# A change to a kernel

A Trainium2 kernel in Tile. Each change is traced through the code before it is run; then its result is given, and at the end why.

## The inputs

From the reference program:

~~~python
D_MODEL = 1024
BATCH = 1
SEQ = 256
DEPTH = 2
CHUNK = 64
DN_HEADS = 8
DN_DK = 128
DN_DV = 128
DN_WIDTH = DN_HEADS * DN_DK
CONV_K = 4
SA_HEADS = 8
SA_HD = 128
SA_WIDTH = SA_HEADS * SA_HD
IDX_HEADS = 8
IDX_HD = 64
TOPK_MAX = 256
Q_BLOCK = 128
XA_HEADS = 4
XA_HD = 256
XA_WIDTH = XA_HEADS * XA_HD
N_MEM = 256
ROPE_THETA = 500000.0
ROPE_DIV = 4
D_FF = ((8 * D_MODEL // 3 + 255) // 256) * 256
N_BRANCH = 3
NORM_EPS = 1e-6
IN_SIZES = (DN_WIDTH, DN_WIDTH, DN_HEADS * DN_DV, DN_HEADS * DN_DV, DN_HEADS, DN_HEADS,
            SA_WIDTH, SA_WIDTH, SA_WIDTH, IDX_HEADS * IDX_HD, IDX_HD, IDX_HEADS,
            XA_WIDTH, N_BRANCH * D_MODEL)
N_IN = sum(IN_SIZES)
GRID_W = 64
CTX_LEN = 256
N_EVEN = (DEPTH + 1) // 2
N_ODD = DEPTH // 2
N_MOD = 6
EPS = 1e-6
ROPE_BASE = 10000.0
POOL_WINDOWS = (2, 4, 8, 16)
POOL_GROUP = D_MODEL // 16
POOL_WIDTH = POOL_GROUP * len(POOL_WINDOWS)
DIFF_HEAD_DIM = 64
DIFF_V_DIM = 2 * DIFF_HEAD_DIM
MLA_HEADS = D_MODEL // 128
def setup_inputs(seed=0):
    out = dict(first_inputs(seed))
    for name, value in second_inputs(seed + 1).items():
        if name != "x":
            out[name + "_2"] = value
    return out
def setup_inputs(seed=0):
    import zlib
    import numpy as np
    out = dict(_drawn_inputs(seed))
    spreads = {}
    factors = {'norm_mem': 5.749,
     'dn_norm': 3.416,
     'mod_b_2': 2.856,
     'pool_scale_2': 2.674,
     'q_norm_g_2': 5.73,
     'kv_norm_g_2': 4.273}
    for name, (base, spread) in spreads.items():
        noise = np.random.default_rng([zlib.crc32(name.encode()), seed]).standard_normal(out[name].shape)
        drawn = base * np.exp(spread * noise) if base else spread * noise
        out[name] = __import__('jax').numpy.asarray(drawn.astype(out[name].dtype))
    for name, factor in factors.items():
        out[name] = (out[name] * factor).astype(out[name].dtype)
    return out
~~~

## The kernel

This version passes the check below. Parts that the changes do not touch are left out, as marked.

~~~python
import math
from contextlib import ExitStack, contextmanager
import numpy as np
import concourse.bass as bass
import concourse.tile as tile
from concourse import mybir
F32 = mybir.dt.float32
F32R = mybir.dt.float32r
I32 = mybir.dt.int32
AF = mybir.ActivationFunctionType
OP = mybir.AluOpType
AX = mybir.AxisListType
PSUM = bass.MemoryType.PSUM
P = 128
# ... lines 15 to 19 left out
FF = 2816
# ... lines 21 to 28 left out
CST_SECOND = ["trif", "slot", "axcos", "axsin", "invcnt", "half"]
def _constants():
    i = np.arange(P)
    f = np.float32
    same = (i[:, None] // 64) == (i[None, :] // 64)
# ... lines 34 to 40 left out
    for s in (1, 2, 4, 8, 16, 32):
        pair = (i[:, None] // (2 * s)) == (i[None, :] // (2 * s))
        c[f"lev{s}"] = (pair & ((i[None, :] // s) % 2 == 1) & ((i[:, None] // s) % 2 == 0)).astype(f)
# ... lines 44 to 52 left out
    c["slot"] = np.tile(i.astype(f)[None], (P, 1))
# ... lines 54 to 59 left out
    ct = np.concatenate([cos[0], cos[0], cos[1], cos[1]], axis=1)
    st = np.concatenate([-sin[0], sin[0], -sin[1], sin[1]], axis=1)
# ... lines 62 to 64 left out
    for g, w in enumerate((2, 4, 8, 16)):
        n = np.clip(t + w // 2, 0, S) - np.clip(t - w // 2, 0, S)
        cnt[(g % 2) * 64:(g % 2) * 64 + 64, g // 2] = (1.0 / n).astype(f)
    c["invcnt"] = cnt.reshape(P, 2 * S)
    half = np.zeros((P, 2), f)
    half[:64, 0] = 1.0
    half[64:, 1] = 1.0
    c["half"] = half
    off, table, parts = 0, {}, []
    for k in CST_ALL + CST_FIRST + CST_SECOND:
        table[k] = (off, c[k].shape[1])
        parts.append(c[k])
        off += c[k].shape[1]
    return table, np.ascontiguousarray(np.concatenate(parts, axis=1).astype(f))
CST_AT, CST = _constants()
class Acts:
    def __init__(self, n=256):
# ... lines 82 to 87 stand in the diff
        s = slice(j * 256, (j + 1) * 256)
        for k in self.hi_at:
            X.hi_at[k], X.lo_at[k] = self.hi_at[k][:, s], self.lo_at[k][:, s]
        return X
    def hi(self, k):
        return self.hi_at[k]
    def lo(self, k):
        return self.lo_at[k]
    def put(self, i, hi, lo):
        for b in range(2):
            s = slice(b * 256, (b + 1) * 256)
            self.hi_at[2 * i + b], self.lo_at[2 * i + b] = hi[:, s], lo[:, s]
def halves(ap):
# ... lines 101 to 107 left out
def spread(col, n, m):
    return col[:, :, None].to_broadcast([P, n, m])
class Kernel:
# ... lines 111 to 122 left out
    BUFS = {"x": 4, "c": 4, "h": 8, "u": 16, "o": 12, "d": 22, "w": 5, "e": 4}
    PS_BUFS = {"mm": 4, "pa": 3, "md": 1}
    def __init__(self, ctx, tc, I, out, dbg=None):
        self.ctx, self.tc, self.nc, self.I, self.out, self.dbg = ctx, tc, tc.nc, I, out, dbg
# ... lines 127 to 129 left out
        self.wp = e(tc.tile_pool(name="wts", bufs=1))
        self.up = e(tc.tile_pool(name="uni", bufs=1))
# ... lines 132 to 139 left out
    def nm(self, s):
        self.n += 1
        return f"{s}_{self.n}"
    def U(self, tag, dt=F32):
        return self.up.tile([P, 512], dt, name=self.nm(tag), tag=tag, bufs=self.BUFS[tag])
    def tmp(self, tag, shape, dt=F32, bufs=2):
        return self.sp.tile(shape, dt, name=self.nm(tag), tag=tag, bufs=bufs)
    def one(self, name, shape, dt=F32):
        return self.fp.tile(shape, dt, name=name, tag=name)
    def ps(self, tag):
        return self.pp.tile([P, 512], F32, name=self.nm(tag), tag=tag, bufs=self.PS_BUFS[tag])
    def mm(self, out, lhsT, rhs, start, stop):
        self.nc.tensor.matmul(out, lhsT, rhs, start=start, stop=stop, skip_group_check=True)
    def tr(self, out, in_, start=True, stop=True):
        n = in_.shape[0]
        self.nc.tensor.matmul(out, in_, self.c["ident"][:n, :n], start=start, stop=stop,
                              is_transpose=True, skip_group_check=True)
    def tt(self, out, a, b, op):
        self.nc.vector.tensor_tensor(out, a, b, op=op)
    def ts(self, out, a, s1, s2=None, op0=OP.mult, op1=None):
        if op1 is None:
            self.nc.vector.tensor_scalar(out, a, s1, None, op0=op0)
        else:
            self.nc.vector.tensor_scalar(out, a, s1, s2, op0=op0, op1=op1)
    def stt(self, out, a, s, b, op0, op1, accum=None):
        self.nc.vector.scalar_tensor_tensor(out, a, s, b, op0=op0, op1=op1, accum_out=accum)
    def act(self, out, in_, func, bias=0.0, scale=1.0, accum=None):
        kw = {}
        if accum is not None:
            kw["accum_out"] = accum
        self.nc.scalar.activation(out, in_, func, bias=bias, scale=scale, **kw)
    def fill(self, n):
        drip, self.drip = self.drip, 0
        for _ in range(n):
# ... lines 174 to 177 left out
    def later(self, n):
        at = self.tc.cur_priority
        self.tc.cur_priority = at + n
        yield
        self.tc.cur_priority = at
    @contextmanager
    def along(self, steps, rate):
        kept = self.todo, self.drip, self.owed, self.cap
        self.todo, self.drip, self.owed, self.cap = steps, rate, 0, 99
        yield
        self.todo, self.drip, self.owed, self.cap = kept
        for _ in steps:
# ... lines 190 to 198 left out
    def split(self, hi, lo, src):
        self.nc.scalar.copy(hi, src)
        self.tt(lo, src, hi.bitcast(F32), OP.subtract)
    def pairs(self, units, tag, low=None):
        X = Acts()
        for i, x in enumerate(units):
# ... lines 205 to 208 left out
    def rsqrt(self, v, n):
        i = self.tmp("rs_i", [P, 16], I32)[:, :n]
        self.nc.vector.tensor_scalar(i, v.bitcast(I32), 1, None, op0=OP.logical_shift_right)
        yi = self.tmp("rs_y", [P, 16], I32)[:, :n]
        self.ts(yi, i, -1.0, float(0x5F3759DF), OP.mult, OP.add)
        y = yi.bitcast(F32)
        for _ in range(3):
# ... lines 216 to 224 left out
    def load_consts(self, pool, key, names):
        o = CST_AT[names[0]][0]
        n = sum(CST_AT[k][1] for k in names)
        t = pool.tile([P, n], F32, name=f"cst_{key}", tag=f"cst_{key}")
# ... lines 229 to 232 left out
    def load_vectors(self, pool, key, vecs):
        at, r = {}, 0
        rows = []
        for names, ap in vecs:
            names = [names] if isinstance(names, str) else names
            n = ap.shape[0]
            for i, name in enumerate(names):
                at[name] = r + i * n // len(names)
            rows.append((r, n, ap))
            r += n
        cols = pool.tile([P, r], F32, name=f"vec_{key}", tag=f"vec_{key}")
        for g in range(0, r, P):
            ge = min(r, g + P)
            rt = self.U("e")[:, 0:P]
            for (o, n, ap) in rows:
# ... lines 248 to 250 left out
            pt = self.ps("pa")
            self.tr(pt[:, :ge - g], rt[:ge - g, :])
            self.nc.vector.tensor_copy(cols[:, g:ge], pt[:, :ge - g])
        return lambda name, k=0, n=1: cols[:, at[name] + k:at[name] + k + n]
    def granules(self, w, KC, segs):
        nc = self.nc
        segs = [(w,) + sg if len(sg) == 2 else sg for sg in segs]
        cw = sum(sg[2] for sg in segs)
        step, sub = max(1, self.GRAN // cw), max(1, self.SUB // cw)
        for k0 in range(0, KC, step):
            nk = min(step, KC - k0)
            raw = self.wp.tile([P, nk, cw], F32, name=self.nm("raw"), tag="raw", bufs=self.W_BUFS[0])
            o = 0
            for (ws, c0, n) in segs:
                nc.sync.dma_start(raw[:, :, o:o + n],
                                  ws[k0 * P:(k0 + nk) * P, c0:c0 + n].rearrange("(k p) n -> p k n", p=P))
                o += n
            for s0 in range(0, nk, sub):
                ns = min(sub, nk - s0)
                part = raw[:, s0:s0 + ns]
                h = self.wp.tile([P, ns, cw], F32R, name=self.nm("wh"), tag="wh", bufs=self.W_BUFS[1])
                l = self.wp.tile([P, ns, cw], F32R, name=self.nm("wl"), tag="wl", bufs=self.W_BUFS[2])
                with self.tc.high_priority(self.AHEAD):
                    nc.scalar.copy(h, part)
                    self.tt(l, part, h.bitcast(F32), OP.subtract)
                yield k0 + s0, ns, h, l
# ... lines 277 to 280 left out
    def lin_fm(self, w, KC, X, segs, evict):
        N = X.n
        nf = sum(sg[-1] for sg in segs) // P
        pb = 512 // N
        nb = nf // pb
        tags = ["mm"] * nb
        if N == 512:
            self.flip = not self.flip
            if self.flip:
                tags = ["pa", "pa", "pa", "md"][:nb]
        ps = [self.ps(t) for t in tags]
        for k0, nk, h, l in self.granules(w, KC, segs):
            for kk in range(nk):
                k = k0 + kk
                xh, xl = X.hi(k), X.lo(k)
                for f in range(nf):
                    b, q = divmod(f, pb)
                    o = ps[b][:, q * N:(q + 1) * N]
                    fs = slice(f * P, f * P + P)
                    self.mm(o, h[:, kk, fs], xh, k == 0 and q == 0, False)
                    self.mm(o, l[:, kk, fs], xh, False, False)
                    self.mm(o, h[:, kk, fs], xl, False, k == KC - 1 and q == pb - 1)
        for b in range(nb):
            evict(b, ps[b])
# ... lines 305 to 311 stand in the diff
            for kk in range(nk):
# ... lines 313 to 321 stand in the diff
            if k0 + nk < KC:
                yield True
        for i, t in enumerate(toks):
            evict(t, ps[i])
        yield True
    def inv_rms(self, units, width):
        ps = self.ps("pa")
        acc = self.U("w")
        self.act(acc, units[0], AF.Square)
        for x in units[1:]:
            sq = self.U("w")
            self.act(sq, x, AF.Square)
            self.tt(acc, acc, sq, OP.add)
# ... lines 335 to 343 left out
        rb = self.ps("pa")
# ... lines 345 to 350 left out
    def norm_plain(self, units, gain):
        rb = self.inv_rms_rows(units, D)
        for i, x in enumerate(units):
            for b, h in enumerate(halves(x)):
                self.stt(h, h, gain(2 * i + b), rb[:, 0:256], OP.mult, OP.mult)
    def norm(self, units, gain, tag):
        rb = self.inv_rms_rows(units, D)
        X = Acts()
        for i, x in enumerate(units):
            hf = self.U("w")
            for b, (d, h) in enumerate(zip(halves(hf), halves(x))):
# ... lines 362 to 366 left out
    def norm_late(self, units, gain, tag):
        X = Acts()
        for i, x in enumerate(units):
            hi, lo = self.U(tag, F32R), self.U(tag, F32R)
            for b in range(2):
                h = halves(hi)[b]
                self.act(h, halves(x)[b], AF.Copy, scale=gain(2 * i + b))
                self.stt(halves(lo)[b], halves(x)[b], gain(2 * i + b), h.bitcast(F32), OP.mult, OP.subtract)
            X.put(i, hi, lo)
        rb = self.inv_rms_rows(units, D)
        X.inv = self.tmp("inv", [P, 256], bufs=1)
# ... lines 378 to 386 left out
    def to_fm(self, raws, tag):
        units = [self.U(tag) for _ in range(4)]
        for t in range(2):
            for hf in range(2):
                pt = self.ps("pa")
                for b in range(4):
                    self.tr(pt[:, b * P:(b + 1) * P], raws[t, hf][:, b * P:(b + 1) * P], b == 0, b == 3)
                for i in range(2):
                    dst = units[hf * 2 + i].rearrange("p (b t) -> p b t", b=2)[:, :, t * P:(t + 1) * P]
                    src = heads(pt[:, i * 256:(i + 1) * 256], 2)
                    if i:
                        self.nc.scalar.copy(dst, src)
                    else:
                        self.nc.vector.tensor_copy(dst, src)
# ... lines 401 to 403 left out
    def residual(self, w, KC, X, x):
        for c in range(2):
            def ev(b, ps, c=c):
                self.tt(x[c * 2 + b], x[c * 2 + b], ps, OP.add)
            self.lin_fm(w, KC, X, [(c * 512, 512)], ev)
    def swiglu_in(self, gate, up, X, tag, c0=0, c1=FF // 256, alone=0):
        A = Acts(X.n)
        nu = X.n // 256
        def finish(c, b, g, u, out):
            th, t2 = self.U("e"), self.U("e")
            if X.inv is not None:
                inv = X.inv[:, None, :].to_broadcast([P, 2, 256])
# ... lines 416 to 418 left out
            self.act(th, g, AF.Tanh, scale=0.5)
            self.stt(th, th, 1.0, g, OP.add, OP.mult)
            if X.inv is not None:
                self.tt(heads(th, 2), heads(th, 2), inv, OP.mult)
            self.tt(t2, th, u, OP.mult)
            hi, lo = out
            self.act(hi, t2, AF.Copy, scale=0.5)
            self.stt(lo, t2, 0.5, hi.bitcast(F32), OP.mult, OP.subtract)
        segs_of = lambda c: [(gate[0], gate[1] + c * 256, 256), (up[0], up[1] + c * 256, 256)]
        pairs = {}
        if nu == 2:
            for c in range(c0, c1):
                pairs[c] = [[self.U(tag, F32R) for _ in range(2)] for _ in range(2)]
                for b in range(2):
                    k = (c - c0) * 2 + b
                    A.hi_at[k], A.lo_at[k] = pairs[c][b]
        for j in (1, 0):
            for c in range(c0, c0 + alone):
                got = []
                def ev(b, ps, got=got, j=j, c=c):
                    got.append(ps)
# ... lines 440 to 443 left out
                self.lin_fm(None, KD, X.part(j), segs_of(c), ev)
        for c in range(c0 + alone, c1):
            segs = segs_of(c)
            got = []
            def ev(b, ps, c=c):
                got.append(ps)
                if b < nu:
                    return
                if nu == 1:
                    out = self.U(tag, F32R), self.U(tag, F32R)
                    A.put(c - c0, *out)
# ... lines 455 to 457 left out
            self.lin_fm(None, KD, X, segs, ev)
        return A
    def finish_half(self, g, u, q, out):
        e = self.U("e")
        th, t2 = halves(e)
        g, u = halves(g)[q], halves(u)[q]
        hi, lo = out
        self.act(th, g, AF.Tanh, scale=0.5)
        self.stt(th, th, 1.0, g, OP.add, OP.mult)
        self.tt(t2, th, u, OP.mult)
        self.act(hi, t2, AF.Copy, scale=0.5)
        self.stt(lo, t2, 0.5, hi.bitcast(F32), OP.mult, OP.subtract)
    def first_block(self):
        nc, I = self.nc, self.I
# ... lines 472 to 482 left out
            self.fp = es.enter_context(self.tc.tile_pool(name="first", bufs=1))
# ... lines 484 to 496 left out
    def layer(self, l, x, X, mem):
        I = self.I
        W = I["w_in"][l]
# ... lines 500 to 517 left out
        U = self.dsa_proj(l, X, W)
        oxa, odn = self.pairs(oxa, "d"), self.pairs(odn, "d", "o")
        at = self.tc.cur_priority
# ... lines 521 to 529 left out
        X = self.norm_late(x, lambda k: self.vec(f"ffn{l}", k), "h")
        A = self.swiglu_in((I["w_ffn_in"][l], 0), (I["w_ffn_in"][l], FF), X, "d")
# ... lines 532 to 539 left out
        X = self.norm(x, lambda k: self.vec(f"mix{l + 1}", k), "h") if l + 1 < DEPTH else None
        return X, mem
    def rope_tables(self):
        nc = self.nc
        pi = self.fp.tile([P, 2], I32, name="pos_i", tag="pos_i")
        src = self.I["positions"][0]
# ... lines 546 to 548 left out
        room = self.U("w")
        at = [0]
        def col():
# ... lines 552 to 594 left out
    def dn_setup(self, l, X, W):
        nc, I = self.nc, self.I
        ba = self.tmp("ba", [P, 2, 16])
        self.sq = {}
        def ev(t, ps):
# ... lines 600 to 609 left out
        room = self.U("w")
# ... lines 611 to 629 left out
        ps = self.ps("pa")
# ... lines 631 to 646 left out
    def dn_gate(self, l, hg, X, W):
        def ev(t, ps):
            th = self.U("e")
# ... lines 650 to 654 left out
    def dn_project(self, l, hg, X, W, steps):
        nc = self.nc
        self.kvq = {}
        for which in (1, 2, 0):
            units = []
            def ev(b, ps, which=which, units=units):
# ... lines 661 to 668 left out
                th = self.U("e")
# ... lines 670 to 676 left out
        ps = self.ps("pa")
        n = 0
        for a, name in enumerate("kq"):
            for b, x in enumerate(self.kvq[name]):
                sq = self.U("w")
                self.act(sq, x, AF.Square)
                for q in range(2):
                    for t in range(2):
                        col = a * 8 + t * 4 + b * 2 + q
# ... lines 686 to 692 left out
    def dn_solve(self, l, hg):
# ... lines 694 to 700 left out
        for t in range(2):
            g = {"rq": rkq[:, 8 + t * 4:12 + t * 4]}
            def src(x, h):
                return blk(x, h)[:, t * P:(t + 1) * P]
            pt = self.ps("pa")
# ... lines 706 to 709 left out
            pt = self.ps("pa")
# ... lines 711 to 714 left out
            pt = self.ps("pa")
# ... lines 716 to 719 left out
            gb = self.ps("pa")
# ... lines 721 to 737 left out
            gb2 = self.ps("pa")
# ... lines 739 to 745 left out
            pa = self.ps("pa")
# ... lines 747 to 750 left out
            pg = self.ps("pa")
# ... lines 752 to 759 left out
            pt = self.ps("pa")
# ... lines 761 to 770 left out
                px = self.ps("pa")
# ... lines 772 to 775 left out
                pu = self.ps("pa")
# ... lines 777 to 779 left out
                    pt = self.ps("pa")
# ... lines 781 to 787 left out
    def dn_scan(self, l, hg, grp, odn):
# ... lines 789 to 794 left out
        for t in range(2):
# ... lines 796 to 805 left out
            pw = self.ps("pa")
# ... lines 807 to 810 left out
            pv = self.ps("pa")
            for h in range(4):
                self.mm(pv[:, S4[h]], g["U"][:, S4[h]], g["vb"][:, S4[h]], h == 0, False)
            po = self.ps("pa")
# ... lines 815 to 826 left out
                    psn = self.ps("pa")
# ... lines 828 to 834 left out
            junk = d()
# ... lines 836 to 848 left out
            pt = self.ps("pa")
# ... lines 850 to 857 left out
    def rope(self, x1, x2, cos, sin, shape):
        n = math.prod(shape[1:])
        room = self.U("w")
# ... lines 861 to 871 left out
        U = {}
# ... lines 873 to 902 left out
            pt = self.ps("pa")
# ... lines 904 to 907 left out
            pt = self.ps("pa")
# ... lines 909 to 918 left out
                ps = self.ps("pa")
# ... lines 920 to 944 left out
    def dsa_attn(self, l, U, sel):
        nc = self.nc
        osa = []
        scale = 128 ** -0.5
        parts = ((0, slice(0, 128)), (1, slice(128, 384)))
# ... lines 950 to 958 left out
                    pt = self.ps("pa")
# ... lines 960 to 967 left out
                po = self.ps("pa")
# ... lines 969 to 971 left out
                    ps = self.ps("pa")
# ... lines 973 to 987 left out
                    pt = self.ps("pa")
# ... lines 989 to 1004 left out
    def mem_kv(self, l, Xm, mk, mv):
        nc = self.nc
        Wm = self.I["w_mem_kv"][l]
        for cc in range(2):
            def ev(b, ps):
# ... lines 1010 to 1014 left out
        for cc in range(2):
            def ev(t, ps, cc=cc):
# ... lines 1017 to 1020 left out
    def mem_attn(self, l, X, W, kv):
# ... lines 1022 to 1024 left out
        for cc in range(2):
            def ev(b, ps):
# ... lines 1027 to 1031 left out
        scale = 256 ** -0.5
        for h in range(4):
# ... lines 1034 to 1056 left out
            for dh in range(2):
                col = h * 256 + dh * P
# ... lines 1059 to 1066 left out
    def merge(self, l, X, W, n, br, o):
        I = self.I
# ... lines 1069 to 1074 left out
        gates = {}
        for cc in range(2):
            def ev(b, ps, cc=cc):
# ... lines 1078 to 1082 left out
        for cc in range(2):
            def ev(b, ps, cc=cc):
# ... lines 1085 to 1099 left out
    def modulation(self):
        nc, I = self.nc, self.I
        self.mods = []
        c2 = self.cond("c", 0, 16)
        th = self.tmp("cth", [P, 16], bufs=1)
        self.act(th, c2, AF.Tanh, scale=0.5)
# ... lines 1106 to 1108 left out
        for g in range(2):
            hi = cT[:, :, 2 * g:2 * g + 1]
            src = th[:, g * 8:g * 8 + 8].rearrange("p (k o) -> p k o", o=1)
            nc.scalar.copy(hi, src)
            self.tt(cT[:, :, 2 * g + 1:2 * g + 2], src, hi.bitcast(F32), OP.subtract)
        for i in range(DEPTH):
# ... lines 1115 to 1117 left out
            for ch in range(12):
# ... lines 1119 to 1126 left out
                row = self.U("e")
# ... lines 1128 to 1131 left out
                pair = ps[:, 0:16].rearrange("p (b o s) -> p b o s", b=4, o=2)
# ... lines 1133 to 1143 left out
    def norm_mod(self, i, which, units, j, tag, whole=False, r=None):
# ... lines 1145 to 1149 left out
        X, out = Acts(), []
# ... lines 1151 to 1168 left out
    def gated_residual(self, i, which, w, KC, X, units, j):
        self.need(i, which * 6 + 5)
        mod = self.mods[i][0]
        gate = lambda k, j: mod[:, which * 24 + 16 + k, j:j + 1]
        for c in range(2):
            def ev(b, ps, c=c):
# ... lines 1175 to 1180 left out
        X = Acts(512)
# ... lines 1182 to 1207 left out
    def second_block(self, x):
        nc, I = self.nc, self.I
        lat = x
        with ExitStack() as es:
            self.fp = es.enter_context(self.tc.tile_pool(name="second", bufs=1))
# ... lines 1213 to 1242 left out
            parts = ((0, 4), (4, 7), (7, 11))
            rows = lambda a, b: (wd[a * 256:b * 256], (b - a) * 2)
            A = [None] * 3
# ... lines 1246 to 1264 left out
                pt = self.ps("pa")
# ... lines 1266 to 1274 left out
        nc, I = self.nc, self.I
# ... lines 1276 to 1294 left out
    def even_proj(self, j, X, M, tag):
        nc = self.nc
        W = self.I["even_w_in_2"][0]
        qk = {}
        for cc in (4, 5, 0, 2, 1, 3):
            def ev(t, ps, cc=cc):
# ... lines 1301 to 1313 left out
                pt = self.ps("pa")
# ... lines 1315 to 1326 left out
    def pool_branch(self, W, X, M, tag):
        nc = self.nc
        def ev(_, ps):
            L = 272
            hi, lo = self.U(tag, F32R), self.U(tag, F32R)
            pp = self.ps("pa")
            for b in range(2):
# ... lines 1334 to 1342 left out
                pair = (s2, s4)
                if b == 1:
                    s8 = step(s4, 4, 268, 2, 2)
                    s16 = step(s8, 8, 264, 4, 4)
                    pair = (s8, s16)
# ... lines 1348 to 1361 left out
    def even_attn(self, j, M, tag):
        nc = self.nc
        scale = 64 ** -0.5
        streams = (1,) if j else (0, 1)
        k0, nk = (256, 256) if j else (0, 512)
        ns = nk // P
        vt = [(st, t) for st in streams for t in range(2)]
        for hp in range(3):
            po = self.ps("pa")
# ... lines 1371 to 1378 left out
                        ps = self.ps("mm")
# ... lines 1380 to 1392 left out
                    pt = self.ps("pa")
# ... lines 1394 to 1403 left out
            junk = self.U("w")
# ... lines 1405 to 1414 left out
            pt = self.ps("pa")
# ... lines 1416 to 1422 left out
    def odd_layer(self, lat, X):
        nc, I, c = self.nc, self.I, self.c
        W = I["odd_w_in_2"][0]
        def scaled(ps, n, tag):
            ss = self.tmp("ess", [P, 4])[:, 0:1]
            junk = self.U("w")
# ... lines 1429 to 1435 left out
        def ev(t, ps):
# ... lines 1437 to 1458 left out
            pt = self.ps("pa")
# ... lines 1460 to 1471 left out
            pt = self.ps("pa")
# ... lines 1473 to 1481 left out
            pt = self.ps("pa")
# ... lines 1483 to 1488 left out
        for cc in range(4):
            qt = {}
            def ev(t, ps):
# ... lines 1492 to 1496 left out
            pt, pr = self.ps("pa"), self.ps("pa")
# ... lines 1498 to 1510 left out
        for hp in range(4):
            pk = [self.ps("mm") for _ in range(2)]
            pv = [self.ps("mm") for _ in range(2)]
            for k0, nk, h, l in self.granules(I["w_ukv_2"][0], 2, [(hp * 512, 512)]):
                for kk in range(nk):
                    k = k0 + kk
                    for a in range(2):
                        fs = slice(a * 256, a * 256 + P)
                        self.mm(pk[a], h[:, kk, fs], KV.hi(k), k == 0, False)
                        self.mm(pk[a], l[:, kk, fs], KV.hi(k), False, False)
                        self.mm(pk[a], h[:, kk, fs], KV.lo(k), False, k == 1)
                    hv, lv = (heads(x[:, kk], 2)[:, :, P:] for x in (h, l))
                    for t in range(4):
                        o = heads(halves(pv[t // 2])[t % 2], 2)
                        s = slice(t * P, (t + 1) * P)
# ... lines 1526 to 1528 left out
            kT.append([self.U("d") for _ in range(2)])
            vv.append([self.U("d") for _ in range(2)])
            for a in range(2):
                nc.scalar.copy(kT[hp][a], pk[a])
                nc.vector.tensor_copy(vv[hp][a], pv[a])
        self.moe_setup()
        scale = 192 ** -0.5
        O = Acts()
        for hp in range(4):
            po = self.ps("md")
            for a in range(2):
                for t in range(2):
                    s = slice(a * 256 + t * P, a * 256 + (t + 1) * P)
                    ps = self.ps("mm")
# ... lines 1543 to 1545 left out
                    nc.vector.tensor_reduce(out=mx, in_=ps, op=OP.max, axis=AX.X)
                    self.ts(mx, mx, -scale)
                    sm = self.tmp("esm", [P, 2], bufs=6)[:, 0:1]
                    p = self.U("u")
                    self.act(p, ps, AF.Exp, bias=mx, scale=scale, accum=sm)
                    nc.vector.reciprocal(sm, sm)
                    self.ts(p, p, sm)
                    pt = self.ps("pa")
                    for n in range(4):
                        self.tr(pt[:, n * P:(n + 1) * P], p[:, n * P:(n + 1) * P], n == 0, n == 3)
                    pT = self.U("w")
                    nc.scalar.copy(pT, pt)
# ... lines 1558 to 1566 left out
        self.dump("lato", [((i,), t) for i, t in enumerate(lat)])
        self.moe(lat)
    def moe_setup(self):
        nc, I, c = self.nc, self.I, self.c
        one = self.one
        rw = one("rw", [P, 8, 8])
# ... lines 1573 to 1575 left out
        shift = mod[:, 24:32, 0:1].to_broadcast([P, 8, 8])
        rws = one("rws", [P, 8, 8])
        self.tt(rws, rw, shift, OP.mult)
        rsum = one("rsum", [P, 8])
        nc.vector.tensor_reduce(out=rsum, in_=rws.rearrange("p k e -> p e k"), op=OP.add, axis=AX.X)
        rwg = one("rwg", [P, 8, 8])
        self.tt(rwg, rw, gains[1][:, :, 0:1].to_broadcast([P, 8, 8]), OP.mult)
        bias = one("rbias", [P, 8])
        ps = self.ps("pa")
        self.mm(ps[:, 0:8], c["ones"], rsum, True, True)
        nc.vector.tensor_copy(bias, ps[:, 0:8])
        shr = [self.U("u") for _ in range(2)]
        for hf in range(2):
# ... lines 1589 to 1591 left out
            ps = self.ps("pa")
            self.mm(ps, c["ones"], dg, True, True)
            nc.scalar.copy(shr[hf], ps)
        self.router = rwg, bias, shr
    def moe(self, lat):
        nc, I, c = self.nc, self.I, self.c
        one = self.one
        rwg, bias, shr = self.router
        gains = self.mods[1][1]
        with self.tc.high_priority(self.ROUTE):
            r = self.inv_rms(lat, D)
            ps = self.ps("pa")
# ... lines 1604 to 1606 left out
            nc.scalar.copy(raw, ps[0:8, 0:256])
            ps = self.ps("pa")
            for t in range(2):
                self.tr(ps[:, t * 8:t * 8 + 8], raw[:, t * P:(t + 1) * P], t == 0, t == 1)
            rows = {}
            for hf in range(2):
                ys = [self.U("u") for _ in range(2)]
                for i, y in enumerate(ys):
                    for b in range(2):
                        k = hf * 4 + i * 2 + b
                        self.act(halves(y)[b], blk(lat, k), AF.Copy, scale=gains[1][:, k, 0:1])
                for t in range(2):
                    pt = rows[t, hf] = self.ps("mm")
                    for b in range(4):
                        self.tr(pt[:, b * P:(b + 1) * P], blk(ys, b)[:, t * P:(t + 1) * P], b == 0, b == 3)
            lgs = one("lgs", [P, 2, 8])
            for t in range(2):
                self.stt(lgs[:, t], ps[:, t * 8:t * 8 + 8], r[:, t:t + 1], bias, OP.mult, OP.add)
            sel = one("sel", [P, 2, 8])
            wt = one("wt", [P, 2, 8])
            for t in range(2):
                lg = lgs[:, t]
                mx = self.tmp("emx", [P, 2], bufs=6)[:, 0:1]
                nc.vector.tensor_reduce(out=mx, in_=lg, op=OP.max, axis=AX.X)
# ... lines 1631 to 1633 left out
                self.act(pr, lg, AF.Exp, bias=mx, accum=sm)
# ... lines 1635 to 1638 left out
                top = self.tmp("top", [P, 8])
                nc.gpsimd.memset(top, -5.0)
                nc.vector.tensor_copy(top[:, 0:2], m8[:, 0:2])
                rep = self.tmp("rep", [P, 8])
                nc.vector.match_replace(rep, top, pr, -1.0)
# ... lines 1644 to 1648 left out
            pp = self.ps("pa")
            self.mm(pp[:, 0:16], c["trif"], sel.rearrange("p t e -> p (t e)"), True, False)
            self.mm(pp[:, 8:16], c["ones"], sel[:, 0], False, True)
            pos = one("pos", [P, 2, 8])
            self.tt(pos.rearrange("p t e -> p (t e)"), pp[:, 0:16], sel.rearrange("p t e -> p (t e)"), OP.mult)
            self.ts(pos, pos, -1.0, None, OP.add)
            cnt = self.ps("pa")
            for t in range(2):
                self.mm(cnt[:, 0:8], c["ones"], sel[:, t], t == 0, t == 1)
            th, tl = {}, {}
            for t, hf in rows:
                y = self.U("w")
                self.stt(y, rows[t, hf], r[:, t:t + 1], shr[hf], OP.mult, OP.add)
                hi, lo = self.U("o", F32R), self.U("o", F32R)
                self.split(hi, lo, y)
                th[t, hf], tl[t, hf] = hi, lo
            def slots(cols):
                n = P * len(cols)
                G = []
                for t in range(2):
                    g = self.U("c", F32R)[:, 0:n]
                    for q, col in enumerate(cols):
                        self.ts(g[:, q * P:(q + 1) * P], c["slot"], col[0][t], None, OP.is_equal)
# ... lines 1672 to 1677 stand in the diff
        nc.vector.tensor_copy(tab[:, 2:4], wt)
        nc.vector.tensor_copy(tab[:, 4], cnt[:, 0:8])
# ... lines 1680 to 1715 stand in the diff
            e = nc.values_load(infoi[0:1, col:col + 1], engines=(mybir.EngineType.SP,), min_val=0, max_val=7)
            return [I[w][0, bass.ds(e, 1)].rearrange("o k n -> (o k) n") for w in names]
        def cols(j):
            return [tab[:, t, j:j + 1] for t in range(2)], [tab[:, 2 + t, j:j + 1] for t in range(2)]
        second = one("second", [P, 2])
# ... lines 1721 to 1727 stand in the diff
        self.AHEAD = ahead
        self.cap = 99
        self.todo = most_chosen()
# ... lines 1731 to 1772 stand in the diff
            pass
    def expert_steps(self, lat, W, tiles, spans, tag):
        nc = self.nc
        gate2 = lambda k: self.mods[1][0][:, 40 + k, 0:1]
        rows = [(xs, q) for xs, q, _, _ in tiles]
        ws, GT = [], []
        for _, _, G, wts in tiles:
            pw = self.ps("pa")
            for t in range(2):
                self.mm(pw[:, 0:1], G[t].bitcast(F32), wts[t], t == 0, t == 1)
            w = self.tmp("ws", [P, 1], bufs=4)
            nc.vector.tensor_copy(w, pw[:, 0:1])
            ws.append(w)
            pt = self.ps("pa")
            for t in range(2):
                self.tr(pt[:, t * P:(t + 1) * P], G[t].bitcast(F32), t == 0, t == 1)
            g = self.U(tag, F32R)[:, 0:256]
            nc.scalar.copy(g, pt[:, 0:256])
            GT.append(g)
        yield True
        for j0, j1 in spans:
            A = [Acts(P) for _ in tiles]
            for j in range(j0, j1):
# ... lines 1796 to 1820 stand in the diff
            down = W[2][j0 * 512:min(j1 * 512, FF), :]
            for cc in range(2):
                parts = []
                def ev(_, ps, cc=cc, parts=parts):
                    hi, lo = self.U("h", F32R), self.U("h", F32R)
                    w = ws[len(parts)][:, 0:1]
                    self.act(hi, ps, AF.Copy, scale=w)
                    self.stt(lo, ps, w, hi.bitcast(F32), OP.mult, OP.subtract)
                    parts.append((hi, lo))
                    if len(parts) < len(tiles):
                        return
                    ops = [(p, g) for pair, g in zip(parts, GT) for p in pair]
                    for b in range(2):
                        po = self.ps("pa")
                        for q in range(2):
                            fs = slice((b * 2 + q) * P, (b * 2 + q + 1) * P)
                            for n, (p, g) in enumerate(ops):
                                self.mm(halves(po)[q], p[:, fs], g, q == 0 and n == 0, q == 1 and n == len(ops) - 1)
                        for q in range(2):
# ... lines 1840 to 1846 stand in the diff
    k.second_block(k.first_block())
_INS = ['x', 'mem', 'positions', 'norm_mix', 'norm_mem', 'w_in', 'b_gate', 'conv_w', 'a_log', 'dt_bias', 'dn_norm',
        'w_mem_kv', 'w_branch', 'w_out', 'norm_ffn', 'w_ffn_in', 'w_ffn_out', 'norm_final', 'c_2', 'ctx_2', 'c_ctx_2',
        'norm1_g_2', 'norm2_g_2', 'mod_w_2', 'mod_b_2', 'even_w_in_2', 'pool_w_2', 'pool_scale_2', 'lambda_q1_2',
        'lambda_k1_2', 'lambda_q2_2', 'lambda_k2_2', 'even_w_out_2', 'ffn_w_gate_2', 'ffn_w_up_2', 'ffn_w_down_2',
        'odd_w_in_2', 'q_norm_g_2', 'kv_norm_g_2', 'w_uq_2', 'w_ukv_2', 'odd_w_out_2', 'router_w_2', 'moe_w_gate_2',
        'moe_w_up_2', 'moe_w_down_2', 'final_norm_g_2']
def kernel(**inputs):
    import concourse.bacc as _bacc
    from concourse.bass_utils import run_bass_kernel_spmd as _run
    nc = _bacc.Bacc("TRN2", target_bir_lowering=False, num_devices=1)
    arrays, args = {}, {}
    for name, a in [(n, inputs[n]) for n in _INS] + [("cst", CST)]:
        a = np.ascontiguousarray(a)
        arrays[f"in_{name}_dram"] = a
        args[name] = nc.dram_tensor(f"in_{name}_dram", a.shape, mybir.dt.from_np(a.dtype), kind="ExternalInput").ap()
# ... lines 1863 to 1867 left out
~~~

## The check

Each version is built for the chip and then run in the instruction-level simulator with its race detector on. The run must end, and the outputs must be finite and agree with the reference within bounds. A version can fail by a data race, a semaphore race, a deadlock, NaN or inf, wrong values, a read of memory that it has not written, or a refusal by the build. The simulator fills memory that was never written with NaN and refuses most reads of bytes that still belong to an earlier tile. Tile gives a tile its slot at its first write; tiles of one tag take their slots in the order in which the code first writes them, while other ready work may be reordered; a deadlock over slots is found when the kernel is built.

## Change 1, to the kernel above

~~~diff
--- before.py
+++ after.py
@@ -82,6 +82,7 @@
         self.n = n
         self.hi_at = {}
         self.lo_at = {}
+        self.both_at = {}
         self.inv = None
     def part(self, j):
         X = Acts()
@@ -305,7 +306,7 @@
     def lin_tm(self, w, KC, X, toks, segs, evict):
         for _ in self.steps_tm(w, KC, X, toks, segs, evict):
             pass
-    def steps_tm(self, w, KC, X, toks, segs, evict, k1=0):
+    def steps_tm(self, w, KC, X, toks, segs, evict):
         cw = sum(sg[-1] for sg in segs)
         ps = [self.ps("mm") for _ in toks]
         for k0, nk, h, l in self.granules(w, KC, segs):
@@ -313,9 +314,13 @@
                 k = k0 + kk
                 for i, t in enumerate(toks):
                     A, t = t if X is None else (X, t)
-                    xh = A.hi(k1 + k)[:, t * P:(t + 1) * P]
-                    xl = A.lo(k1 + k)[:, t * P:(t + 1) * P]
                     o = ps[i][:, :cw]
+                    if A.both_at:
+                        self.mm(o, A.both_at[k], h[:, kk], k == 0, False)
+                        self.mm(o, A.both_at[k], l[:, kk], False, k == KC - 1)
+                        continue
+                    xh = A.hi(k)[:, t * P:(t + 1) * P]
+                    xl = A.lo(k)[:, t * P:(t + 1) * P]
                     self.mm(o, xh, h[:, kk], k == 0, False)
                     self.mm(o, xh, l[:, kk], False, False)
                     self.mm(o, xl, h[:, kk], False, k == KC - 1)
@@ -1672,6 +1677,26 @@
                     G.append(g)
                 xs = self.gather(th, tl, G, n)
                 return [(xs, q, [g[:, q * P:(q + 1) * P] for g in G], col[1]) for q, col in enumerate(cols)]
+            def slots64(col):
+                G = []
+                for t in range(2):
+                    g = self.U("c", F32R)[:, 0:P]
+                    for q in range(2):
+                        self.ts(g[:, q * 64:(q + 1) * 64], c["slot"][:, 0:64], col[0][t], None, OP.is_equal)
+                    G.append(g)
+                xs = Acts(64)
+                for i in range(2):
+                    ps = self.ps("pa")
+                    for b in range(4):
+                        for q, parts in enumerate((th, tl)):
+                            for t in range(2):
+                                self.mm(ps[:, b * P + q * 64:b * P + (q + 1) * 64], parts[t, i][:, b * P:(b + 1) * P],
+                                        G[t][:, 0:64], b == 0 and q == 0 and t == 0, b == 3 and q == 1 and t == 1)
+                    y = self.U("u", F32R)
+                    nc.scalar.copy(y, ps)
+                    for b in range(4):
+                        xs.both_at[4 * i + b] = y[:, b * P:(b + 1) * P]
+                return xs, 0, G, col[1]
             zero = slots([([pos[:, t, 0:1] for t in range(2)], [wt[:, t, 0:1] for t in range(2)])])
         tab = one("tab", [P, 6, 8])
         nc.vector.tensor_copy(tab[:, 0:2], pos)
@@ -1680,36 +1705,42 @@
         nc.vector.tensor_copy(tab[:, 5], c["slot"][:, 0:8])
         self.dump("pos", [((), tab[:, 0:2])])
         self.dump("wt", [((), wt)])
-        key = one("key", [P, 8])
-        nc.gpsimd.memset(key, -1.0)
-        self.stt(key[:, 1:8], tab[:, 4, 1:8], 8.0, tab[:, 5, 1:8], OP.mult, OP.subtract)
-        big = one("big", [P, 1])
-        nc.vector.tensor_reduce(out=big, in_=key, op=OP.max, axis=AX.X)
-        top1 = one("top1", [P, 8])
-        self.ts(top1, key, big, None, OP.is_equal)
-        hot1 = top1[:, None, :].to_broadcast([P, 6, 8])
-        swap = one("swap", [P, 6, 8])
-        first = one("first", [P, 6])
-        self.tt(swap, tab, hot1, OP.mult)
-        nc.vector.tensor_reduce(out=first, in_=swap, op=OP.add, axis=AX.X)
-        self.tt(swap, tab[:, :, 1:2].to_broadcast([P, 6, 8]), tab, OP.subtract)
-        self.tt(swap, swap, hot1, OP.mult)
-        self.tt(tab, tab, swap, OP.add)
-        nc.vector.tensor_copy(tab[:, :, 1], first)
+        def exchange(key, j, name):
+            big = one(f"big{name}", [P, 1])
+            nc.vector.tensor_reduce(out=big, in_=key, op=OP.max, axis=AX.X)
+            top1 = one(f"top{name}", [P, 8])
+            self.ts(top1, key, big, None, OP.is_equal)
+            hot1 = top1[:, None, :].to_broadcast([P, 6, 8])
+            swap = one(f"swap{name}", [P, 6, 8])
+            first = one(f"first{name}", [P, 6])
+            self.tt(swap, tab, hot1, OP.mult)
+            nc.vector.tensor_reduce(out=first, in_=swap, op=OP.add, axis=AX.X)
+            self.tt(swap, tab[:, :, j:j + 1].to_broadcast([P, 6, 8]), tab, OP.subtract)
+            self.tt(swap, swap, hot1, OP.mult)
+            self.tt(tab, tab, swap, OP.add)
+            nc.vector.tensor_copy(tab[:, :, j], first)
+        key = one("key", [P, 2, 8])
+        nc.gpsimd.memset(key, -1e6)
+        self.stt(key[:, 0, 1:8], tab[:, 4, 1:8], 8.0, tab[:, 5, 1:8], OP.mult, OP.subtract)
+        exchange(key[:, 0], 1, "a")
+        self.stt(key[:, 1, 2:8], tab[:, 4, 2:8], -8.0, tab[:, 5, 2:8], OP.mult, OP.subtract)
+        exchange(key[:, 1], 7, "b")
+        room = one("room", [P, 8])
+        for j, n in ((slice(0, 8), P), (slice(1, 2), 192), (slice(7, 8), 64)):
+            nc.gpsimd.memset(room[:, j], float(n))
         over = one("over", [P, 8])
-        self.ts(over, tab[:, 4], float(P), None, OP.is_gt)
-        nc.gpsimd.memset(over[:, 1:2], 0.0)
+        self.tt(over, tab[:, 4], room, OP.is_gt)
         rank = one("rank", [P, 8])
         nc.vector.tensor_tensor_scan(rank, c["ones"][:, 0:8], over, 0.0, op0=OP.mult, op1=OP.add)
-        hot = one("hot", [P, 2, 8])
-        info = one("info", [P, 11])
+        hot = one("hot", [P, 3, 8])
+        info = one("info", [P, 12])
         nc.vector.tensor_copy(info[:, 0:8], tab[:, 5])
         nc.vector.tensor_copy(info[:, 8:9], rank[:, 7:8])
-        for q in range(2):
+        for q in range(3):
             junk = self.tmp("jk", [P, 8])
             self.stt(hot[:, q], rank, float(q + 1), over, OP.is_equal, OP.mult)
             self.stt(junk, hot[:, q], 1.0, tab[:, 5], OP.mult, OP.mult, accum=info[:, q + 9:q + 10])
-        infoi = one("infoi", [P, 11], I32)
+        infoi = one("infoi", [P, 12], I32)
         nc.vector.tensor_copy(infoi, info)
         names = ("moe_w_gate_2", "moe_w_up_2", "moe_w_down_2")
         def weights(col):
@@ -1721,7 +1752,7 @@
         self.ts(second, tab[:, 0:2, 1], -float(P), None, OP.add)
         def most_chosen():
             w = weights(1)
-            tiles = slots([cols(1), ([second[:, t:t + 1] for t in range(2)], cols(1)[1])])
+            tiles = slots([cols(1)]) + [slots64(([second[:, t:t + 1] for t in range(2)], cols(1)[1]))]
             yield from self.expert_steps(lat, w, tiles, ((0, 2), (2, 4), (4, 6)), "w")
         ahead, self.AHEAD = self.AHEAD, 0
         self.need(1, 11)
@@ -1731,42 +1762,43 @@
         self.drip, self.owed = self.HOT
         self.expert(lat, [I[w][0, 0] for w in names], zero)
         for j in (2, 4, 6):
-            for q, tile_ in enumerate(slots([cols(j), cols(j + 1)])):
+            pair = slots([cols(j), cols(j + 1)]) if j < 6 else slots([cols(6)]) + [slots64(cols(7))]
+            for q, tile_ in enumerate(pair):
                 self.expert(lat, weights(j + q), [tile_])
         self.drip = 0
         for _ in self.todo:
             pass
-        n_over = nc.values_load(infoi[0:1, 8:9], min_val=0, max_val=2)
+        n_over = nc.values_load(infoi[0:1, 8:9], min_val=0, max_val=3)
         def more(r):
-            if r == 2:
+            if r == 3:
                 return
             with self.tc.If(n_over > r):
-                mine = one("mine", [P, 4])
-                for q in range(4):
+                mine = one(f"mine{r}", [P, 5])
+                for q, row in enumerate([tab[:, q] for q in range(4)] + [room]):
                     junk = self.tmp("jk", [P, 8])
-                    self.stt(junk, hot[:, r], 1.0, tab[:, q], OP.mult, OP.mult, accum=mine[:, q:q + 1])
-                self.ts(mine[:, 0:2], mine[:, 0:2], -float(P), None, OP.add)
+                    self.stt(junk, hot[:, r], 1.0, row, OP.mult, OP.mult, accum=mine[:, q:q + 1])
+                self.tt(mine[:, 0:2], mine[:, 0:2], mine[:, 4:5].to_broadcast([P, 2]), OP.subtract)
                 col = [mine[:, t:t + 1] for t in range(2)], [mine[:, 2 + t:3 + t] for t in range(2)]
                 self.expert(lat, weights(9 + r), slots([col]))
                 more(r + 1)
         more(0)
     def gather(self, th, tl, G, n):
         xs = Acts(n)
-        for i in range(4):
+        nb = 512 // n
+        for i in range(0, 8, nb):
             tiles = []
             for parts in (th, tl):
                 ps = self.ps("pa")
                 y = self.U("u", F32R)
-                for q in range(2):
-                    k = 2 * i + q
+                for q in range(nb):
+                    k = i + q
                     for t in range(2):
                         self.mm(ps[:, q * n:(q + 1) * n], parts[t, k // 4][:, (k % 4) * P:(k % 4 + 1) * P], G[t],
-                                q == 0 and t == 0, q == 1 and t == 1)
-                self.nc.scalar.copy(y[:, :2 * n], ps[:, :2 * n])
+                                q == 0 and t == 0, q == nb - 1 and t == 1)
+                self.nc.scalar.copy(y, ps)
                 tiles.append(y)
-            for q in range(2):
-                k = 2 * i + q
-                xs.hi_at[k], xs.lo_at[k] = (y[:, q * n:(q + 1) * n] for y in tiles)
+            for q in range(nb):
+                xs.hi_at[i + q], xs.lo_at[i + q] = (y[:, q * n:(q + 1) * n] for y in tiles)
         return xs
     def expert(self, lat, W, tiles):
         for _ in self.expert_steps(lat, W, tiles, ((0, 6),), "e"):
@@ -1796,25 +1828,42 @@
                 n = min(512, FF - j * 512)
                 k0 = (j - j0) * 4
                 gates = []
-                def gate(_, ps, n=n, gates=gates):
-                    s = self.U(tag)[:, :n]
-                    self.act(s, ps[:, :n], AF.Tanh, scale=0.5)
-                    self.stt(s, s, 1.0, ps[:, :n], OP.add, OP.mult)
+                def whole(t, ps, n=n):
+                    if not t[0].both_at:
+                        return ps[:, :n]
+                    s = self.U(tag)[0:64, :n]
+                    nc.scalar.copy(s, ps[64:128, :n])
+                    self.tt(s, s, ps[0:64, :n], OP.add)
+                    return s
+                def gate(t, ps, n=n, gates=gates, whole=whole):
+                    g = whole(t, ps)
+                    s = self.U(tag)[0:g.shape[0], :n]
+                    self.act(s, g, AF.Tanh, scale=0.5)
+                    self.stt(s, s, 1.0, g, OP.add, OP.mult)
                     gates.append(s)
-                def up(t, ps, n=n, gates=gates, k0=k0):
+                def up(t, ps, n=n, gates=gates, k0=k0, whole=whole):
                     s = gates.pop(0)
-                    self.tt(s, s, ps[:, :n], OP.mult)
+                    self.tt(s, s, whole(t, ps), OP.mult)
                     pt = self.ps("pa")
-                    for b in range(n // P):
-                        self.tr(pt[:, b * P:(b + 1) * P], s[:, b * P:(b + 1) * P], b == 0, b == n // P - 1)
+                    m, a, nb = s.shape[0], A[rows.index(t)], n // P
+                    for b in range(nb):
+                        self.tr(pt[:, b * m:(b + 1) * m], s[:, b * P:(b + 1) * P], b == 0, b == nb - 1)
+                    if m == 64:
+                        d = self.U("d", F32R)[:, :n]
+                        hi, lo = (d.rearrange("p (b s c) -> p b s c", b=nb, s=2)[:, :, q] for q in range(2))
+                        src = pt[:, :nb * 64].rearrange("p (b c) -> p b c", b=nb)
+                        self.act(hi, src, AF.Copy, scale=0.5)
+                        self.stt(lo, src, 0.5, hi.bitcast(F32), OP.mult, OP.subtract)
+                        for b in range(nb):
+                            a.both_at[k0 + b] = d[:, b * P:(b + 1) * P]
+                        return
                     if n == 512:
                         hi, lo = self.U("d", F32R), self.U("d", F32R)
                     else:
                         hi, lo = halves(self.U("d", F32R))
                     self.act(hi, pt[:, :n], AF.Copy, scale=0.5)
                     self.stt(lo, pt[:, :n], 0.5, hi.bitcast(F32), OP.mult, OP.subtract)
-                    a = A[rows.index(t)]
-                    for b in range(n // P):
+                    for b in range(nb):
                         a.hi_at[k0 + b], a.lo_at[k0 + b] = hi[:, b * P:(b + 1) * P], lo[:, b * P:(b + 1) * P]
                 yield from self.steps_tm(W[0], KD, None, rows, [(j * 512, n)], gate)
                 yield from self.steps_tm(W[1], KD, None, rows, [(j * 512, n)], up)
@@ -1840,7 +1889,7 @@
                             k = cc * 4 + b * 2 + q
                             xk = blk(lat, k)
                             self.stt(xk, halves(po)[q], gate2(k), xk, OP.mult, OP.add)
-                yield from self.steps_tm(down, len(A[0].hi_at), None, [(a, 0) for a in A], [(cc * 512, 512)], ev)
+                yield from self.steps_tm(down, len(A[0].hi_at or A[0].both_at), None, [(a, 0) for a in A], [(cc * 512, 512)], ev)
 def first_then_second(ctx, tc, I, out, dbg=None):
     k = Kernel(ctx, tc, I, out, dbg)
     k.load_consts(k.cp, "all", CST_ALL)
~~~

### Trace

1. The hunks in order.
 - `Acts.__init__` gains `both_at`.
 - `steps_tm` loses `k1` and gains a branch that uses `both_at[k]` as the stationary operand with `h` and `l`, on tag "mm".
 - `slots64` is new: two "c" tiles, two "pa" banks and two "u" tiles.
 - `exchange` swaps twice in `tab`; `key` becomes [P,2,8]; `room` is new; `hot` becomes [P,3,8]; `info`/`infoi` become 12 wide.
 - `most_chosen` and j = 6 use a 64-slot tile. The `If` nest is three deep, with `mine{r}` [P,5].
 - `gather` packs `nb = 512 // n` blocks per bank.
 - `gate`/`up` get `whole`, a 64-row form and one "d" tile per j. The down call takes its length from `hi_at or both_at`.

2. Does `slots64` build what `steps_tm` expects? For i=0, b=0, q=0 (hi), t=0 the output is `ps[:, 0:64]` with start set. Then q=1 (lo) fills 64:128, and b=3, q=1 ends at 448:512. Only the first matmul has start. It clears the bank's bits, so each later column range is overwritten on its t=0 matmul and added to on t=1. That is the skill's PSUM page idiom of one `first_mm` per bank with disjoint columns. `parts[t, i][:, b*P:...]` is feature block 4i+b, and `both_at[4*i + b]` stores it. The keys run 0..7, which matches KD = 8.

3. Does the 64 form compute the same product? The stationary block is [hi64 | lo64], so PSUM rows 0..63 hold hi·(h+l) and rows 64..127 hold lo·(h+l). `whole` copies rows 64..127 into `s[0:64]` and adds `ps[0:64]`. The add has one PSUM input and one SBUF input, so it keeps to the limit of one PSUM tensor per VectorE instruction. ScalarE may read PSUM. The copy starts its input at partition 64 and its output at 0, both on quadrant starts; the Trainium skill gives no prohibition, though it does not expressly state that the two may differ. The sum precedes Tanh, so the nonlinearity sees complete values.

4. Shapes in `up`: s is [64, n], and `tr` takes `ident[:64,:64]` and writes [128,64] per block. For n=512, nb=4: `pt[:, 0:256]` is written and `src` is exactly that. `d` splits as b=4, s=2, c=64, which is 512. For n=256, nb=2: 2·2·64 = 256, and `src` is `pt[:, :128]`. Every byte of `d[:, b*P:(b+1)*P]` is written by `act` (hi) and `stt` (lo). A strided `hi.bitcast(F32)` already occurs in `modulation`.

5. Down projection: `len(A[0].hi_at or A[0].both_at)` is 8 for span (0,2) in `most_chosen`. For span (4,6) it is 4+2 = 6, and `down` has 2816−2048 = 768 rows = 6·128. For column 7 alone, both_at has 5·4+2 = 22 keys and 22·128 = 2816. The output rows are hi and lo halves. `ws` must hold each weight twice: `G` is written for q=0 and q=1 with the same 64 columns, so `pw` has 128 rows with the weight repeated. GT is likewise doubled, so the scatter matmul adds both halves. This closes.

6. Does `rows.index(t)` pick the right tile? In `most_chosen` both entries have q=0 but different `Acts` objects, and `Acts` shows no custom equality. The evict loop passes `toks` elements, which are tuples, so `t[0].both_at` is valid.

7. `gather`, n=128: nb=4, i=0 and 4; q=3 writes 384:512 with stop. n=256: nb=2, i=0,2,4,6, as before. The full-bank copy reads only written columns in both cases.

8. First exchange: key 0 is −1e6 and the others are cnt·8−id, all distinct. Column 1 moves into the winner's place and `first` into column 1. Second: −8·cnt−id is at least −2055, above −1e6, so columns 0 and 1 cannot win. The minimum of columns 2..7 goes to 7. `tt(tab, tab, swap)` writes weights with rounding near 1e-7, which is harmless.

9. Can n_over exceed 3? There are 512 choices. Columns 0 and two of 2..6 above 128 force column 1 ≥ 129, which makes 516 > 512. Column 7 above 64 needs 6·65 = 390, leaving 122. Column 0 at 129 does not fit, nor does a column of 2..6 at 129 with column 1 ≥ 129, nor column 1 at 193 (193+390 = 583). So three is the most: 129+193+129 = 451. `max_val=3`, `hot` with three rows and info columns 9..11 agree.

10. Does an overflow tile cover the rest? Column 0 or another: 128+128 = 256. Column 1: 192 + 128. Column 7 has at most 85 tokens, below 192. `mine[:, 0:2]` minus the chosen room gives slots from 0. `second` is pos−128, and 64 slots take 128..191, which joins room 192 without gap. Unchosen −1 values stay negative.

11. Tag "w", 5 slots, in `most_chosen`: two GT, s for tile 0, `whole` for tile 1, s for tile 1 make 5. In `up`, tile 0's s has had its last read when tile 1's `whole` is written, leaving 4 at most. The main path uses "e": GT, whole, s are 3 of 4.

12. Tag "c", 4 slots. For j=6: 2+2 = 4, with j=4's tiles last read in an earlier head. `most_chosen` writes 4. If it starts inside `expert(zero)` after its head, zero's two have had their last read. Would a start during `expert` of column 2 deadlock? Then j=2's pair would be held until column 3's head, giving 6. The start depends on `HOT` and `fill`, whose deciding lines are left out. `self.todo` is set right before `expert(zero)`, whose many granules drip it, so the printed order supports the early start.

13. Tag "u", 16 slots: zero 4, `most_chosen` 6, then j=2 takes 8; 14 are live after zero. Tag "d" falls: at most 6 per span, with 11 on the main path. Tag "mm": 2+1. Tag "h": 4+2 of 8. All fit.

14. `mine{r}` has separate tags, so no nested reuse. `room` is written by `memset` before `over` and before `mine`; Tile orders GpSimd against VectorE. The growth in the small tiles is minor. `k1` has no printed user besides its default.

15. Weighing: no certain fault appears. The riskiest new access is `nc.scalar.copy(s, ps[64:128, :n])`. It reads rows that the 128-column `both_at` matmul has written, and `self.tt(s, s, ps[0:64, :n], OP.add)` completes it. The remaining risk is the "c" count of step 12, if the dripped generator started late. The forecast is a pass.

Verdict before the run: it passes the check (chance of passing: 83 in 100).

### Result

The version passed the check.

## Why change 1 passed

A near version deadlocked:

~~~text
DeadlockException: Deadlock detected!
Tile u_6550_29344 (needed by I-29345, InstTensorCopy from kernel.py::1696) is waiting for a slot of tag 'u' of pool 'uni' (bufs=16); all of that tag's slots are held by u_6425_28881, u_6427_28888, u_6429_28895, u_6431_28902, u_6433_28909, u_6435_28916, u_6437_28923, u_6439_28930, u_6532_29266, u_6534_29273, u_6536_29280, u_6538_29287, u_6540_29294, u_6542_29301, u_6544_29308, u_6546_29315.
Tile wh_6607_29525 (needed by I-29527, InstTensorCopy from kernel.py::275) is waiting for a slot of tag 'wh' of pool 'wts' (bufs=5); all of that tag's slots are held by wh_6583_29448, wh_6598_29495, wh_6600_29502, wh_6603_29511, wh_6605_29518.
[cut]
~~~

From that version to this one:

~~~diff
--- before.py
+++ after.py
@@ -1785,19 +1785,19 @@
     def gather(self, th, tl, G, n):
         xs = Acts(n)
-        for i in range(4):
+        nb = 512 // n
+        for i in range(0, 8, nb):
             tiles = []
             for parts in (th, tl):
                 ps = self.ps("pa")
                 y = self.U("u", F32R)
-                for q in range(2):
-                    k = 2 * i + q
+                for q in range(nb):
+                    k = i + q
                     for t in range(2):
                         self.mm(ps[:, q * n:(q + 1) * n], parts[t, k // 4][:, (k % 4) * P:(k % 4 + 1) * P], G[t],
-                                q == 0 and t == 0, q == 1 and t == 1)
-                self.nc.scalar.copy(y[:, :2 * n], ps[:, :2 * n])
+                                q == 0 and t == 0, q == nb - 1 and t == 1)
+                self.nc.scalar.copy(y, ps)
                 tiles.append(y)
-            for q in range(2):
-                k = 2 * i + q
-                xs.hi_at[k], xs.lo_at[k] = (y[:, q * n:(q + 1) * n] for y in tiles)
+            for q in range(nb):
+                xs.hi_at[i + q], xs.lo_at[i + q] = (y[:, q * n:(q + 1) * n] for y in tiles)
         return xs
     def expert(self, lat, W, tiles):
~~~

The place that the near version overfilled is tag "u" with `BUFS` 16. `most_chosen` is set as `self.todo` just before `self.expert(lat, [I[w][0, 0] for w in names], zero)`, so its tiles can be written while zero's `xs` is still to be read.

In the near version `gather` packed two blocks per bank for every `n`. At n = 128 it took 4 × 2 = 8 tiles and filled only half of each. Two runs of eight appear among the holders: `u_6425` to `u_6439`, likely zero's, and `u_6532` to `u_6546`, likely from `slots([cols(1)])`. They fill all 16 slots. The waiting `u_6550`, needed by an `InstTensorCopy`, is likely the first `y` of `slots64`. `most_chosen` cannot go on, and zero's remaining reads come later in the code, behind its tiles in the tags that both use. The "wh" wait in the message is likely a consequence.

Here `nb = 512 // n` gives nb = 4 at n = 128, hence 2 × 2 = 4 tiles. Zero holds 4 and `most_chosen` 4 + 2 = 6, together 10. After zero, the j = 2 pair (n = 256, 8 tiles) makes 14. The packing stays correct: start is set only on the first matmul of the bank, the column ranges are disjoint, and all 512 columns are written before `self.nc.scalar.copy(y, ps)`. The slot rule comes from Tile and the message; the rule on start bits comes from the Trainium skill's PSUM page.

The trace in hindsight. The forecast was right. Step 13 decided it: zero 4, `most_chosen` 6, then 8 for j = 2, which recount to 10 and 14 of 16; step 7 supplies the packing behind the 4. Step 15 looks for the risk in the copy from `ps[64:128, :n]` and in the "c" count and does not name the "u" slots; the near version's run shows that these were the tight tag, which the two-per-bank packing overfilled. The "c" doubt of step 12 rested on left-out lines of `fill` and on `HOT`. The pass settles that this build has no slot deadlock. The differing start partitions left open in step 3 passed in the simulator, which says nothing about the chip.

To carry over. When a generator dripped into another computation gains tiles from a shared tag, add its tiles to those the outer computation still has to read, and compare the sum with `bufs`. For a gather, count the tiles at each width `n`, since a half-filled tile costs a whole slot.
